# A change to a kernel

A Trainium2 kernel in raw Bass. Each change is traced through the code before it is run; then its result is given, and at the end why.

## The inputs

From the reference program:

~~~python
D_MODEL = 1024
BATCH = 1
SEQ = 512
DEPTH = 2
DEC_BATCH = 8
DEC_SEQ = 8
PAST_LEN = 4096
PAGE_SIZE = 128
CONV_WIDTH = 512
CONV_K = 3
RET_HEADS = 4
RET_DK = 128
RET_DV = 256
RET_QK_WIDTH = RET_HEADS * RET_DK
RET_V_WIDTH = RET_HEADS * RET_DV
RET_CHUNK = 128
MEM_LEN = 256
MEM_HEADS = 4
MEM_HEAD_DIM = 128
MEM_WIDTH = MEM_HEADS * MEM_HEAD_DIM
N_BRANCH = 3
D_FF = 4 * D_MODEL
ROPE_BASE = 10000.0
LN_EPS = 1e-5
GN_EPS = 1e-6
DEEPNORM_ALPHA = (2 * DEPTH) ** 0.25
DEEPNORM_BETA = (8 * DEPTH) ** -0.25
SPLITS = (CONV_WIDTH, CONV_WIDTH, CONV_WIDTH, RET_QK_WIDTH, RET_QK_WIDTH,
          RET_V_WIDTH, RET_V_WIDTH, MEM_WIDTH, N_BRANCH * D_MODEL)
IN_WIDTH = sum(SPLITS)
kernel_name = "hybrid_conv_retention_memory_deepnorm_step"
_drawn_inputs = setup_inputs
def setup_inputs(seed: int = 0) -> dict:
    key = jax.random.key(seed)
    ks = jax.random.split(key, 24)
    f32 = jnp.float32
    nrm = lambda k, shape, scale: jax.random.normal(k, shape, f32) * scale
    return {
        "x_prompt": nrm(ks[0], (BATCH, SEQ, D_MODEL), 1.0),
        "x_sample": nrm(ks[1], (DEC_BATCH, DEC_SEQ, D_MODEL), 1.0),
        "cache_mem_k": nrm(ks[2], (DEPTH, DEC_BATCH, MEM_LEN, MEM_HEADS, MEM_HEAD_DIM), 1.0),
        "cache_mem_v": nrm(ks[3], (DEPTH, DEC_BATCH, MEM_LEN, MEM_HEADS, MEM_HEAD_DIM), 1.0),
        "state_conv": nrm(ks[4], (DEPTH, DEC_BATCH, CONV_K - 1, CONV_WIDTH), 1.0),
        "state_ret": nrm(ks[5], (DEPTH, DEC_BATCH, RET_HEADS, RET_DK, RET_DV), RET_DK ** -0.5),
        "mem_prompt": nrm(ks[6], (BATCH, MEM_LEN, D_MODEL), 1.0),
        "w_in": nrm(ks[7], (DEPTH, D_MODEL, IN_WIDTH), D_MODEL ** -0.5),
        "b_gate": nrm(ks[8], (DEPTH, N_BRANCH * D_MODEL), 0.02),
        "conv_w": nrm(ks[9], (DEPTH, CONV_K, CONV_WIDTH), CONV_K ** -0.5),
        "ret_gn_g": 1.0 + nrm(ks[10], (DEPTH, RET_V_WIDTH), 0.02),
        "w_conv_out": nrm(ks[11], (DEPTH, CONV_WIDTH, D_MODEL), CONV_WIDTH ** -0.5),
        "w_ret_out": nrm(ks[12], (DEPTH, RET_V_WIDTH, D_MODEL), RET_V_WIDTH ** -0.5),
        "w_mem_out": nrm(ks[13], (DEPTH, MEM_WIDTH, D_MODEL), MEM_WIDTH ** -0.5),
        "w_out": nrm(ks[14], (DEPTH, D_MODEL, D_MODEL), DEEPNORM_BETA * D_MODEL ** -0.5),
        "w_mem_kv": nrm(ks[15], (DEPTH, D_MODEL, 2 * MEM_WIDTH), D_MODEL ** -0.5),
        "ln1_g": 1.0 + nrm(ks[16], (DEPTH, D_MODEL), 0.02),
        "ln1_b": nrm(ks[17], (DEPTH, D_MODEL), 0.02),
        "w_up": nrm(ks[18], (DEPTH, D_MODEL, D_FF), D_MODEL ** -0.5),
        "w_down": nrm(ks[19], (DEPTH, D_FF, D_MODEL), DEEPNORM_BETA * D_FF ** -0.5),
        "ln2_g": 1.0 + nrm(ks[20], (DEPTH, D_MODEL), 0.02),
        "ln2_b": nrm(ks[21], (DEPTH, D_MODEL), 0.02),
    }
def setup_inputs(seed=0):
    import zlib
    import numpy as np
    out = dict(_drawn_inputs(seed))
    spreads = {}
    factors = {'b_gate': 8.0, 'ret_gn_g': 8.0}
    for name, (base, spread) in spreads.items():
        noise = np.random.default_rng([zlib.crc32(name.encode()), seed]).standard_normal(out[name].shape)
        drawn = base * np.exp(spread * noise) if base else spread * noise
        out[name] = __import__('jax').numpy.asarray(drawn.astype(out[name].dtype))
    for name, factor in factors.items():
        out[name] = (out[name] * factor).astype(out[name].dtype)
    return out
~~~

## The kernel

This version passes the check below. Parts that the changes do not touch are left out, as marked.

~~~python
import numpy as np
import concourse.bass as bass
from concourse import mybir
F32 = mybir.dt.float32
F32R = mybir.dt.float32r
ALU = mybir.AluOpType
ACT = mybir.ActivationFunctionType
AX = mybir.AxisListType
DEPTH = 2
D = 1024
SEQ, NB, TS = 512, 8, 8
NS = NB * TS
N = NS + SEQ
HALF = N // 2
P = 128
KT = D // P
CW, H, DK, DV, ML = 512, 4, 128, 256, 256
CHUNK = 128
NCH = SEQ // CHUNK
ALPHA = (2 * DEPTH) ** 0.25
LN_EPS, GN_EPS = 1e-5, 1e-6
ATT_SCALE = P ** -0.5
RET_SCALE = DK ** -0.5
LOG_G = [float(np.log1p(-np.exp2(-5.0 - h))) for h in range(H)]
G_CHUNK = [float(np.exp(CHUNK * g)) for g in LOG_G]
G_TS = [float(np.exp(TS * g)) for g in LOG_G]
PAD = NB * (TS + 2) + SEQ + 2
C_CB, C_CC, C_CH, C_RQ, C_MQ, C_GATE = 0, 512, 1024, 1536, 4608, 5120
# ... lines 29 to 34 stand in the diff
K_SIN = K_COS + N
K_DMP = K_SIN + N
K_DMS = K_DMP + H * P
K_QDP = K_DMS + H * NS
K_QDS = K_QDP + H * P
# ... lines 40 to 47 stand in the diff
for _c in range(NCH):
    SIDE[0] += [("sc", _c), ("kv", _c)]
    SIDE[1] += [("kt", _c), ("kv", _c)]
    SIDE[2] += [("o", _c), ("ot", _c)]
    SIDE[3] += [("o", _c), ("ot", _c)]
SIDE[0] += [("sc", "s")] + [("kvs", _b) for _b in range(NB)]
SIDE[1] += [("kt", "s")] + [("kvs", _b) for _b in range(NB)]
SIDE[2] += [("oT", "s"), ("o", "s"), ("ot", "s")]
SIDE[3] += [("o", "s")]
for _h in range(H):
    for _b in (0, 1):
        SIDE[2 * (_h % 2) + _b] += [("qk", _h), ("pt", _h)] + [("pv", _h)] * (_b == 0)
SIDE[0] += [("qk", "s"), ("pt", "s")]
SIDE[1] += [("pv", "s")]
# ... lines 62 to 70 stand in the diff
def layers(nc, xT, memT, kT_cache, v_cache, conv_state, ret_state, w_in, w_conv_out, w_ret_out,
           w_mem_out, w_out, w_mem_kv, w_up, w_down, vectors, table,
           yT, kT_new, v_new, conv_new, ret_prompt, ret_sample):
    at = [(nc.sbuf_base + 31) // 32 * 32]
    def place(name, shape, dt, offset=None):
        size = 4 * int(np.prod(shape[1:]))
        if offset is None:
            offset, at[0] = at[0], at[0] + (size + 31) // 32 * 32
        return nc.alloc_sbuf_tensor_at(name, shape, dt, offset=offset)
# ... lines 80 to 84 left out
    x_hi = place("x_hi", [P, KT, N], F32R)
    x_lo = place("x_lo", [P, KT, N], F32R)
    a_bhi = here()
    b_hi = place("b_hi", [P, KT, N], F32R)
    a_blo = here()
    b_lo = place("b_lo", [P, KT, N], F32R)
# ... lines 91 to 99 left out
    S = place("S", [P, H, DV], F32, a_r + 8192)
    on = place("on", [P, H, DV], F32, a_r + 12288)
    prod = place("prod", [P, 512], F32, a_r + 16384)
    a_g = here()
# ... lines 104 to 109 left out
    def c_at(name, shape, dt, first):
        return place(name, shape, dt, a_c + 4 * first)
    qT = c_at("qT", [P, H, N], F32, 0)
    kT = c_at("kT", [P, H, N], F32, 2304)
    v = c_at("v", [P, 5, H * DV], F32, 4608)
    km = c_at("km", [P, H, ML], F32, 9728)
    vm = c_at("vm", [P, 2, CW], F32, 10752)
    s_in_c = c_at("s_in_c", [P, 2, H, DV], F32, 9728)
    mt_hi = c_at("mt_hi", [P, KT, ML], F32R, 0)
    mt_lo = c_at("mt_lo", [P, KT, ML], F32R, 2304)
    mt_raw = c_at("mt_raw", [P, KT, ML], F32, 4608)
    mq = c_at("mq", [P, H, N], F32, 0)
    cc = c_at("cc", [P, H, N], F32, 2304)
    pr = c_at("pr", [P, 2, 4, ML], F32, 4608)
    sT = c_at("sT", [P, 2, H, NS], F32, 4608)
    pT_s = c_at("pT_s", [P, 2, H, NS], F32, 5120)
    pr_s = c_at("pr_s", [P, H, ML], F32, 5632)
    pT = c_at("pT", [P, 2, SEQ], F32, 6656)
    kv_c = c_at("kv_c", [P, 2, 1024], F32, 7680)
    kv_z = c_at("kv_z", [P, 2, 1024], F32, 2304)
# ... lines 130 to 139 stand in the diff
    hist = place("hist", [P, H, NB, 2], F32)
    tail = place("tail", [P, H, 2 * (NB + 1)], F32)
    mx = place("mx", [P, 2, H], F32)
    nb = place("nb", [P, 2, H], F32)
    rs = place("rs", [P, 2, H], F32)
    ri = place("ri", [P, 2, H], F32)
    bst = place("bst", [P, H, 6], F32)
    mv = place("mv", [P, H, 2], F32)
# ... lines 148 to 157 stand in the diff
        return vec[:, i:i + 1]
    def s_in(b):
        return s_in_g[:, :, :] if b % 3 == 2 else s_in_c[:, b % 3, :, :]
    def kv_slot(i):
# ... lines 162 to 164 left out
    qb = nc.alloc_psum_tensor("qb", [P, 4, 512], F32)
    def pair(par):
        return gp[:, 2 * par:2 * par + 2, 0:HALF]
    def halves(ap):
        return ap.rearrange("p (a b) -> p a b", a=2)
    sem = nc.alloc_semaphore
# ... lines 171 to 176 left out
    side_full = [sem(f"side_full{i}") for i in range(4)]
    side_free = [sem(f"side_free{i}") for i in range(4)]
# ... lines 179 to 201 left out
    std_in = sem("std_in")
    b_ready = sem("b_ready")
    nb_ready = sem("nb_ready")
# ... lines 205 to 213 stand in the diff
    relu_in = sem("relu_in")
    hid_ready = sem("hid_ready")
    km_out, st_out, tail_out, y_out = sem("km_out"), sem("st_out"), sem("tail_out"), sem("y_out")
    def filled(eng, l, bank, tag):
        eng.wait_ge(side_full[bank], use(l, bank, tag))
    def drained(eng, l, bank, tag):
        eng.wait_ge(side_free[bank], use(l, bank, tag) + 1)
# ... lines 221 to 225 left out
    def _(sp):
        def load(l, t, slot, src):
            sp.wait_ge(split_done, l * TILES + t + 1)
            rows = src.shape[0] * src.shape[1] // P
            sp.dma_start(stage[:, slot, 0:rows * P].rearrange("p (k c) -> p k c", k=rows),
                         src.rearrange("l (k p) c -> p (l k) c", p=P)).then_inc(stage_full[slot], 16)
        def four(l, t, w, col, rows=slice(0, D)):
# ... lines 233 to 260 left out
        sp.wait_ge(km_out, 32 * DEPTH)
# ... lines 262 to 266 left out
    def _(pool):
        pool.sem_inc(split_done, RING)
        with pool.Fori(0, DEPTH * TILES // RING) as it:
            for s in range(RING):
                pool.wait_ge(tile_done, it * RING + s + 1)
                pool.wait_ge(stage_full[s], it * 16 + 16)
                pool.sem_inc(split_begun, 1)
                nc.gpsimd.tensor_scalar(w_hi[:, s, :], stage[:, s, :], 1.0, 1.0, ALU.mult, ALU.mult).then_inc(hi_done, 1)
                pool.wait_ge(hi_done, it * RING + s + 1)
                nc.gpsimd.tensor_tensor(w_lo[:, s, :], stage[:, s, :], w_hi[:, s, :].bitcast(F32),
                                        ALU.subtract).then_inc(split_done, 1)
    @block.tensor
    def _(pe):
        mm = nc.tensor.matmul
        pe.sem_inc(tile_done, RING)
# ... lines 282 to 294 left out
        def tiles_of(buf, first=None):
# ... lines 296 to 303 left out
        def take(l, bank, tag):
            pe.wait_ge(side_free[bank], use(l, bank, tag))
        def f32(out, lhsT, rhs, start=True, stop=True, shared=False):
            return mm(out, lhsT, rhs, start=start, stop=stop, **({"skip_group_check": True} if shared else {}))
# ... lines 308 to 312 left out
        with pe.Fori(0, DEPTH) as l:
# ... lines 314 to 316 left out
            with pe.Fori(0, 2) as j:
                for i in (0, 2):
                    pe.wait_ge(split_done, l * TILES + j * 4 + T_RV + i + 2 + RING)
                    for t in (1, 2, 3, 4, 0):
                        first = 0 if t == 0 else NS + (t - 1) * P
# ... lines 322 to 464 left out
            def qk(h):
                b0 = 2 * (h % 2)
                for bank in (0, 1):
# ... lines 468 to 471 left out
                    last.then_inc(side_full[b0 + bank], 1)
            def pt(h):
                b0 = 2 * (h % 2)
                pe.wait_ge(p_ready, l * 5 + h + 1)
                for m in (0, 1):
# ... lines 477 to 479 left out
                    last.then_inc(side_full[b0 + m], 1)
            def pv(h):
                b0 = 2 * (h % 2)
                drained(pe, l, b0, ("pt", h))
                drained(pe, l, b0 + 1, ("pt", h))
                for m in (0, 1):
                    last = f32(qb[:, b0, :], vm[:, m, h * P:(h + 1) * P], pT[:, m, :], start=(m == 0), stop=(m == 1))
                last.then_inc(side_full[b0], 1)
# ... lines 488 to 508 left out
            for b in range(NB):
# ... lines 510 to 517 left out
                last.then_inc(side_full[0] if b == NB - 1 else kv_used, 1)
            conv(10)
            drained(pe, l, 0, ("qk", "s"))
            for bank in (2, 3):
# ... lines 522 to 525 left out
                last.then_inc(side_full[bank], 1)
# ... lines 527 to 532 left out
            last.then_inc(side_full[0], 1)
            conv(12)
            drained(pe, l, 0, ("pt", "s"))
            take(l, 1, ("pv", "s"))
            for b in range(NB):
# ... lines 538 to 546 left out
                last.then_inc(side_full[1] if b == NB - 1 else kv_used, 1)
            conv(14, 15)
            with pe.Fori(0, 2) as j:
                for i in range(4):
                    product(l, j * 8 + T_AM + 16 + i, j * 4 + (T_AM + 16 + i) // 2, i, *X)
# ... lines 552 to 594 stand in the diff
        act_fn = nc.scalar.activation
        act.dma_start(table_sb[:, :], table).then_inc(table_in, 16)
        act.dma_start(r[:, :, :], xT.rearrange("(k p) n -> p k n", p=P)).then_inc(x_in, 16)
        def free_pair(ins, i):
            ins.then_inc(pair_free[i % 2], 1)
        def gate_tile(l, t, i, br, tile):
            tile_is_done(act, l, t)
            ins = act_fn(halves(gate[:, i, :]), pair(i % 2), ACT.Sigmoid, bias=vcol(V_BG + br * KT + tile))
            free_pair(ins, i)
        act.wait_ge(table_in, 16)
        with act.Fori(0, DEPTH) as l:
# ... lines 606 to 609 left out
            for i in range(8):
                tile_is_done(act, l, T_RQK + i)
                act.wait_ge(rot_done, l * 8 + i + 1)
                act_fn(halves(rot[:, i % 2, 0, :]), pair(i % 2), ACT.Copy)
                act_fn(halves(rot[0:64, i % 2, 1, :]), gp[64:128, 2 * (i % 2):2 * (i % 2) + 2, 0:HALF], ACT.Copy)
                act_fn(halves(rot[64:128, i % 2, 1, :]), gp[0:64, 2 * (i % 2):2 * (i % 2) + 2, 0:HALF],
                       ACT.Copy).then_inc(rot_in, 1)
                act.wait_ge(rot_in, l * 8 + i + 1)
                act.sem_inc(pair_free[i % 2], 1)
# ... lines 619 to 623 left out
            for i in range(4):
                cols = slice(i * 2 * P, (i + 1) * 2 * P)
                act.wait_ge(values_done, l * 4 + i + 1)
                act_fn(v[:, 1:5, cols], gp[:, 0:2, :].rearrange("p a (b c) -> p (a b) c", b=2), ACT.Copy).then_inc(v_ready, 1)
                act.wait_ge(v_ready, l * 8 + 2 * i + 1)
                act.sem_inc(pair_free[0], 1)
                tile_is_done(act, l, T_RV + 2 * i + 1)
                act_fn(v[:, 0, cols], gp[:, 2, 0:2 * P], ACT.Copy).then_inc(v_ready, 1)
                act.wait_ge(v_ready, l * 8 + 2 * i + 2)
                act.sem_inc(pair_free[1], 1)
            def sigmoid(i):
# ... lines 635 to 637 left out
                act_fn(halves(tmp[:, i % 2, :]), pair(i % 2), ACT.Sigmoid).then_inc(sig_in, 1)
            def root(c, p):
                act.wait_ge(var_in, l * 5 + c + 1)
                act_fn(sd[0:p, :], ve[0:p, :], ACT.Sqrt).then_inc(std_in, 1)
            act.wait_ge(vec_in, l * 16 + 16)
            act.wait_ge(rot_done, l * 8 + 8 + 2)
            for c in range(NCH):
# ... lines 645 to 647 left out
                for bank in (2, 3):
                    filled(act, l, bank, ("ot", c))
                    act_fn(oT[:, 4 * (bank - 2):4 * (bank - 1), NS + c * P:NS + (c + 1) * P],
                           qb[:, bank, :].rearrange("p (a b) -> p a b", a=4), ACT.Copy).then_inc(oT_ready, 1)
                    act.wait_ge(oT_ready, l * 8 + 2 * c + bank - 1)
                    act.sem_inc(side_free[bank], 1)
            drained(act, l, 0, ("kv", NCH - 1))
            drained(act, l, 1, ("kv", NCH - 1))
# ... lines 656 to 658 left out
            for b in range(NB):
                if b == 4:
                    gate_tile(l, T_RO + 1, 1, 1, 1)
                drained(act, l, 0, ("kvs", b))
                drained(act, l, 1, ("kvs", b))
# ... lines 664 to 671 left out
            drained(act, l, 1, ("kvs", NB - 1))
            drained(act, l, 2, ("oT", "s"))
# ... lines 674 to 681 left out
            for i in range(4):
                tile_is_done(act, l, T_KV + i)
                act_fn(km[:, i, :], gp[:, 2 * (i % 2), 0:ML], ACT.Copy).then_inc(km_ready, 1)
                act.wait_ge(km_ready, l * 8 + i + 1)
                act.sem_inc(pair_free[i % 2], 1)
            for i in (0, 2):
                tile_is_done(act, l, T_KV + 5 + i)
                for m in range(2):
                    act_fn(vm[:, m, i * P:(i + 2) * P], gp[:, 2 * m, 0:2 * P], ACT.Copy).then_inc(km_ready, 1)
                    act.wait_ge(km_ready, l * 8 + 4 + i + m + 1)
                    act.sem_inc(pair_free[m], 1)
            act.dma_start(kT_new[bass.ds(l, 1), :, :, :].rearrange("l p h m -> (l p) h m"), km[:, :, :]).then_inc(km_out, 16)
            act.dma_start(v_new[bass.ds(l, 1), :, :].rearrange("l (m p) c -> p (l m) c", p=P), vm[:, :, :]).then_inc(km_out, 16)
            for t0, buf, s in ((T_MQ, mq, mq_ready), (T_CC, cc, cc_in)):
                for i in range(4):
                    tile_is_done(act, l, t0 + i)
                    act_fn(halves(buf[:, i, :]), pair(i % 2), ACT.Copy).then_inc(s, 1)
                    act.wait_ge(s, l * 4 + i + 1)
                    act.sem_inc(pair_free[i % 2], 1)
# ... lines 701 to 719 left out
            def exps(n, banks, width, p, out):
                act.wait_ge(nb_ready, l * 5 + n + 1)
                for t in range(4):
                    ins = act_fn(out[0:p, t, :], qb[0:p, banks[t // 2], (t % 2) * ML:(t % 2 + 1) * ML], ACT.Exp,
                                 bias=nb[0:p, n % 2, t:t + 1], scale=ATT_SCALE, accum_out=rs[0:p, n % 2, t:t + 1])
                    if t % 2:
                        ins.then_inc(side_free[banks[t // 2]], 1)
# ... lines 727 to 729 left out
            def transposed(h):
                b0 = 2 * (h % 2)
                for m in range(2):
# ... lines 733 to 735 left out
                    act_fn(pT[:, m, :], qb[:, b0 + m, :], ACT.Copy).then_inc(side_free[b0 + m], 1)
# ... lines 737 to 758 left out
            filled(act, l, 0, ("pt", "s"))
            act_fn(pT_s[:, :, :, :].rearrange("p a b c -> p (a b c)"), qb[:, 0, :], ACT.Copy).then_inc(side_free[0], 1)
            for i in range(2 * KV_RING + 3, 2 * NB):
                cache_next(i)
            act.wait_ge(km_out, l * 32 + 32)
            act.wait_ge(tail_out, l * 16 + 16)
            for j in range(2):
                for i in range(4):
                    if i == 0:
# ... lines 768 to 785 stand in the diff
                    act_fn(x_hi[:, k, :], r[:, k, :], ACT.Identity, bias=vcol(b + k)).then_inc(xh_in, 1)
                for k in range(KT):
                    act.wait_ge(x_ready, l * 16 + 8 * x + 8 + k + 1)
                    ins = act_fn(r[:, k, :], r[:, k, :], ACT.Identity, bias=vcol(b + k))
                    if x == 0:
                        ins.then_inc(act_step, 1)
                        act.wait_ge(act_step, k + 1)
                        ins = act_fn(r[:, k, :], r[:, k, :], ACT.Copy, scale=ALPHA)
                    ins.then_inc(r_ready, 1)
            act.sem_clear(act_step)
            norm(0)
            with act.Fori(0, 4) as g:
                for i in range(8):
                    tile_is_done(act, l, g * 16 + T_FF + i)
                    act.wait_ge(hid_ready, l * 32 + g * 8 + i + 1)
                    act_fn(halves(relu[:, i % 2, :]), pair(i % 2), ACT.Relu).then_inc(relu_in, 1)
                    act.wait_ge(relu_in, l * 32 + g * 8 + i + 1)
                    act.sem_inc(pair_free[i % 2], 1)
# ... lines 804 to 806 left out
    def _(dve):
        vec_ = nc.vector
        steps = [0]
        def link(ins):
            steps[0] += 1
            ins.then_inc(dve_step, 1)
            dve.wait_ge(dve_step, steps[0])
# ... lines 814 to 816 left out
        for i in range(2):
            dve.sem_inc(pair_free[i], 1)
        for i in range(4):
            dve.sem_inc(side_free[i], 1)
        dve.sem_inc(rot_done, 2)
        dve.sem_inc(hid_ready, 2)
# ... lines 823 to 827 left out
        with dve.Fori(0, DEPTH) as l:
            dve.sem_clear(dve_step)
            steps[0] = 0
            for i in range(8):
# ... lines 832 to 835 left out
                vec_.tensor_tensor(dst, rot[:, i % 2, 0, :], rot[:, i % 2, 1, :], ALU.add).then_inc(rot_done, 1)
            def swish(i):
                dve.wait_ge(sig_in, l * 8 + i + 1)
                vec_.scalar_tensor_tensor(halves(sil[:, i, :]), pair(i % 2), vcol(V_GN + i), halves(tmp[:, i % 2, :]),
                                          ALU.mult, ALU.mult).then_inc(pair_free[i % 2], 1)
            dve.wait_ge(vec_in, l * 16 + 16)
            def group_norm(c, p, between=lambda: None):
                for h in range(H):
                    if h % 2 == 0:
                        filled(dve, l, 2 + h // 2, ("o", c))
                    ins = vec_.bn_stats(bst[0:p, h, :], qb[0:p, 2 + h // 2, (h % 2) * DV:(h % 2 + 1) * DV])
                link(ins)
                for h in range(H):
                    ins = vec_.bn_aggr(mv[0:p, h, :], bst[0:p, h, :])
                link(ins)
                vec_.tensor_scalar(ve[0:p, :], mv[0:p, :, 1], GN_EPS, None, ALU.add).then_inc(var_in, 1)
# ... lines 852 to 855 left out
                for h in range(H):
                    ins = vec_.tensor_scalar(on[0:p, h, :], qb[0:p, 2 + h // 2, (h % 2) * DV:(h % 2 + 1) * DV],
                                             mv[0:p, h, 0:1], rstd[0:p, h:h + 1], ALU.subtract, ALU.mult)
                    if h % 2:
                        ins.then_inc(side_free[2 + h // 2], 1)
            link(vec_.memset(S[:, :, :], 0.0))
            for c in range(NCH):
# ... lines 863 to 866 left out
                vec_.tensor_tensor(sc[:, :, :], qb[:, 0, :].rearrange("p (a b) -> p a b", a=H),
                                   const3(K_DMP, H, P), ALU.mult).then_inc(side_free[0], 1)
                filled(dve, l, 1, ("kt", c))
                vec_.tensor_tensor(kn[:, :].rearrange("p (a b) -> p a b", a=H), qb[:, 1, :].rearrange("p (a b) -> p a b", a=H),
                                   const3(K_KDP, H, 1).to_broadcast([P, H, P]), ALU.mult).then_inc(side_free[1], 1)
                swish(2 * c)
                def state():
                    for bank in (0, 1):
                        filled(dve, l, bank, ("kv", c))
                        for h in (2 * bank, 2 * bank + 1):
                            ins = vec_.scalar_tensor_tensor(S[:, h, :], S[:, h, :], G_CHUNK[h],
                                                            qb[:, bank, (h % 2) * DV:(h % 2 + 1) * DV], ALU.mult, ALU.add)
                        ins.then_inc(side_free[bank], 1)
                group_norm(c, P, between=state)
                swish(2 * c + 1)
                drained(dve, l, 1, ("kv", c))
            def gated(k):
# ... lines 884 to 888 left out
                split(b_hi[:, k, NS:N], b_lo[:, k, NS:N], t).then_inc(b_ready, 1)
            link(vec_.tensor_tensor(qd[:, :, 0:NS], qT[:, :, 0:NS], const3(K_QDS, H, NS), ALU.mult))
            filled(dve, l, 0, ("sc", "s"))
            vec_.tensor_tensor(sc[0:NS, :, 0:NS], qb[0:NS, 0, 0:H * NS].rearrange("p (a b) -> p a b", a=H),
                               const3(K_DMS, H, NS, NS), ALU.mult).then_inc(side_free[0], 1)
# ... lines 894 to 897 left out
            for b in range(NB):
# ... lines 899 to 903 left out
                if b >= 1:
                    state_of = b - 1
                    for bank in (0, 1):
                        filled(dve, l, bank, ("kvs", state_of))
                        for h in (2 * bank, 2 * bank + 1):
                            s = s_in(state_of)[:, h, :]
                            ins = vec_.scalar_tensor_tensor(s, s, G_TS[h], qb[:, bank, (h % 2) * DV:(h % 2 + 1) * DV],
# ... lines 911 to 913 left out
            for bank in (0, 1):
                filled(dve, l, bank, ("kvs", NB - 1))
                for h in (2 * bank, 2 * bank + 1):
                    s = s_in(NB - 1)[:, h, :]
                    ins = vec_.scalar_tensor_tensor(s, s, G_TS[h], qb[:, bank, (h % 2) * DV:(h % 2 + 1) * DV],
# ... lines 919 to 933 left out
            for j in range(2):
                for i in range(4):
                    tile_is_done(dve, l, T_RO + 8 * j + 4 + i)
                    vec_.tensor_tensor(halves(r[:, 4 * j + i, :]), pair(i % 2), halves(gate[:, i, :]),
                                       ALU.mult).then_inc(pair_free[i % 2], 1)
            dve.wait_ge(hist_in, l * 16 + 16)
            for i in range(4):
# ... lines 941 to 952 left out
                vec_.tensor_tensor(upr[:, 2 + HALF - NS:2 + SEQ], gp[:, b0 + 1, 0:HALF], c3[:, HALF:N],
                                   ALU.mult).then_inc(pair_free[i % 2], 1)
# ... lines 955 to 957 left out
                for w in range(3):
                    wc = vcol(V_CONV + 4 * w + i)
                    for dst, src in ((c3[:, 0:NS].rearrange("p (b t) -> p b t", b=NB), us[:, :, w:w + TS]),
                                     (c3[:, NS:N], upr[:, w:w + SEQ])):
                        if w == 0:
                            ins = vec_.tensor_scalar(dst, src, wc, None, ALU.mult)
                        else:
                            ins = vec_.scalar_tensor_tensor(dst, src, wc, dst, ALU.mult, ALU.add)
                    link(ins)
            for i in range(4):
                tile_is_done(dve, l, T_CB + i)
                vec_.tensor_tensor(halves(cc[:, i, :]), pair(i % 2), halves(cc[:, i, :]), ALU.mult).then_inc(pair_free[i % 2], 1)
                dve.wait_ge(pair_free[i % 2], l * (TILES // 2) + (T_CB + i) // 2 + 2)
                split(b_hi[:, i, :], b_lo[:, i, :], cc[:, i, :]).then_inc(z_ready, 1)
            def maxima(n, view, p):
                link(vec_.reduce_max(mx[0:p, n % 2, :], view, axis=AX.X))
                vec_.tensor_scalar(nb[0:p, n % 2, :], mx[0:p, n % 2, :], -ATT_SCALE, None, ALU.mult).then_inc(nb_ready, 1)
            def scores(b0, p):
                return qb[0:p, b0:b0 + 2, :].rearrange("p a (b c) -> p (a b) c", b=2)
            def normalise(n, buf, p):
                link(vec_.reciprocal(ri[0:p, n % 2, :], rs[0:p, n % 2, :]))
                for t in range(4):
                    ins = vec_.tensor_scalar(buf[0:p, t, :], buf[0:p, t, :], ri[0:p, n % 2, t:t + 1], None, ALU.mult)
                ins.then_inc(p_ready, 1)
# ... lines 982 to 985 left out
            def head_norm(h):
                for bank in (0, 1):
                    drained(dve, l, 2 * (h % 2) + bank, ("qk", h))
                normalise(h, pr[:, h % 2, :, :], P)
            def head_out(h):
# ... lines 991 to 993 left out
                vec_.tensor_tensor(b_lo[:, 4 + h, NS:N], qb[:, b0, :], b_hi[:, 4 + h, NS:N].bitcast(F32),
                                   ALU.subtract).then_inc(side_free[b0], 1)
            def branch_out(br, n):
                t, m, i = T_AM + 16 * br + 4 + n // 4 * 8 + n % 4, n, n % 4
                tile_is_done(dve, l, t)
                vec_.tensor_tensor(halves(tmp[:, i % 2, :]), pair(i % 2), halves(gate[:, i, :]),
                                   ALU.mult).then_inc(pair_free[i % 2], 1)
# ... lines 1001 to 1020 left out
            filled(dve, l, 0, ("qk", "s"))
            vec_.tensor_copy(sT[:, :, :, :].rearrange("p a b c -> p (a b c)"), qb[:, 0, :]).then_inc(side_free[0], 1)
            filled(dve, l, 2, ("sn", "s"))
            filled(dve, l, 3, ("sn", "s"))
            maxima(4, scores(2, NS), NS)
            drained(dve, l, 2, ("sn", "s"))
            drained(dve, l, 3, ("sn", "s"))
# ... lines 1028 to 1030 left out
            filled(dve, l, 1, ("pv", "s"))
            o4 = qb[:, 1, 0:H * NS].rearrange("p (a b) -> p a b", a=H)
            link(vec_.tensor_copy(b_hi[:, 4:8, 0:NS], o4))
            vec_.tensor_tensor(b_lo[:, 4:8, 0:NS], o4, b_hi[:, 4:8, 0:NS].bitcast(F32), ALU.subtract).then_inc(side_free[1], 1)
            branch_out(0, 6)
# ... lines 1036 to 1043 stand in the diff
                vec_.scalar_tensor_tensor(halves(r[:, m, :]), halves(x_hi[:, m, :].bitcast(F32)), ALPHA, pair(m % 2),
# ... lines 1045 to 1081 stand in the diff
            def group(g, first_step, last):
                n = [0]
                def glink(ins):
                    n[0] += 1
                    ins.then_inc(dve_step, 1)
                    dve.wait_ge(dve_step, first_step + n[0])
                for i in range(8):
                    dve.wait_ge(relu_in, l * 32 + g * 8 + i + 1)
                    t = relu[:, i % 2, :]
                    glink(vec_.tensor_tensor(t, t, t, ALU.mult))
                    glink(vec_.tensor_copy(b_hi[:, i, :], t))
                    vec_.tensor_tensor(b_lo[:, i, :], t, b_hi[:, i, :].bitcast(F32), ALU.subtract).then_inc(hid_ready, 1)
                dve.wait_ge(r_ready, l * 16 + 8)
                for m in range(KT):
                    tile_is_done(dve, l, g * 16 + T_FF + 8 + m)
# ... lines 1097 to 1114 stand in the diff
def state_loads(slot):
    return len(range(slot, NB, 3))
def kv_loads(slot):
    return len(range(slot, 2 * NB, KV_RING))
def shape_table():
    t = np.zeros((P, K_ALL), np.float32)
    pos = np.concatenate([np.tile(4096 + np.arange(TS), NB), np.arange(SEQ)]).astype(np.float32)
    inv = (10000.0 ** (-np.arange(64, dtype=np.float64) / 64)).astype(np.float32)
    ang = (pos[None, :] * inv[:, None]).astype(np.float32).astype(np.float64)
    t[:, K_COS:K_COS + N] = np.concatenate([np.cos(ang)] * 2)
    t[:, K_SIN:K_SIN + N] = np.concatenate([-np.sin(ang), np.sin(ang)])
# ... lines 1126 to 1132 left out
    t[:, K_QDP:K_QDP + H * P] = np.exp((np.arange(P)[None] + 1.0) * g[:, None]).reshape(1, -1)
    t[:, K_QDS:K_QDS + H * NS] = np.exp((np.arange(NS)[None] % TS + 1.0) * g[:, None]).reshape(1, -1)
    t[:, K_KDP:K_KDP + H] = np.exp((CHUNK - 1.0 - np.arange(P))[:, None] * g[None]) * RET_SCALE
    kd = np.exp((TS - 1.0 - np.arange(NS) % TS)[:, None, None] * g[None, None]) * RET_SCALE
# ... lines 1137 to 1143 stand in the diff
    from concourse.bass_utils import run_bass_kernel_spmd
    a = {k: np.asarray(x) for k, x in inputs.items()}
    c = np.ascontiguousarray
    def columns(x):
        return x.reshape(DEPTH, -1, P).transpose(0, 2, 1)
    ins = {
        "xT": c(np.concatenate([a["x_sample"].reshape(NS, D), a["x_prompt"].reshape(SEQ, D)]).T),
        "memT": c(a["mem_prompt"].reshape(ML, D).T),
# ... lines 1152 to 1156 left out
    for w in ("w_in", "w_conv_out", "w_ret_out", "w_mem_out", "w_out", "w_mem_kv", "w_up", "w_down"):
        ins[w] = c(a[w])
    ins["vectors"] = c(np.concatenate(
        [columns(a["b_gate"]), columns(a["ret_gn_g"]), columns(a["conv_w"].reshape(DEPTH, -1)), columns(a["ln1_g"]),
         columns(a["ln1_b"]), columns(a["ln2_g"]), columns(a["ln2_b"])], axis=2))
    ins["table"] = shape_table()
# ... lines 1163 to 1177 left out
~~~

## The check

Each version is built for the chip and then run in the instruction-level simulator with its race detector on. The run must end, and the outputs must be finite and agree with the reference within bounds. A version can fail by a data race, a semaphore race, a deadlock, NaN or inf, wrong values, a read of memory that it has not written, or a refusal by the build. The simulator fills memory that was never written with NaN and refuses most reads of bytes that still belong to an earlier tile.

## Change 1, to the kernel above

~~~diff
--- before.py
+++ after.py
@@ -29,6 +29,7 @@
 T_RQK, T_RV, T_RG, T_RO, T_KV, T_MQ, T_CC, T_CH, T_CB = 0, 8, 16, 24, 40, 48, 52, 56, 60
 T_AM, T_WO, T_FF, TILES = 64, 96, 104, 168
 KV_RING = 5
+SHIFT_TILES = 3
 RING = 4
 PIECE = KT * P
 K_COS = 0
@@ -40,8 +41,8 @@
 K_KDP = K_QDS + H * NS
 K_KDS = K_KDP + H
 K_ID = K_KDS + H * NB
-K_ONE = K_ID + P
-K_ALL = K_ONE + 1
+K_MEAN = K_ID + P
+K_ALL = K_MEAN + P
 V_BG, V_GN, V_CONV, V_LG1, V_LB1, V_LG2, V_LB2 = 0, 24, 32, 44, 52, 60, 68
 V_ALL = 76
 SIDE = [[], [], [], []]
@@ -62,9 +63,9 @@
 SIDE[2] += [("sn", "s")]
 SIDE[3] += [("sn", "s")]
 for _x in range(2):
-    SIDE[0] += [("sum", _x)]
-    SIDE[1] += [("mean", _x), ("rstd", _x)]
-    SIDE[2] += [("mean", _x), ("rstd", _x)]
+    SIDE[0] += [("shift", _x), ("mean", _x)]
+    SIDE[1] += [("shift", _x), ("mean", _x)]
+    SIDE[2] += [("sq", _x)]
     SIDE[3] += [("sq", _x)]
 def use(l, bank, tag):
     return l * len(SIDE[bank]) + SIDE[bank].index(tag) + 1
@@ -130,10 +131,11 @@
     kv_g = place("kv_g", [P, 1024], F32, a_g + 16 * N)
     m_hi = c_at("m_hi", [P, KT, N], F32R, 0)
     m_lo = c_at("m_lo", [P, KT, N], F32R, 4608)
-    sq = c_at("sq", [P, KT, N], F32, 0)
     relu = c_at("relu", [P, 2, N], F32, 0)
-    racc = c_at("racc", [P, N], F32, 9728)
-    row = c_at("row", [P, N], F32, 10304)
+    shift = c_at("shift", [P, N], F32, 9728)
+    racc, dacc, sqacc, var, inv = (place(n, [P, N], F32, a_g + 4 * N * i)
+                                   for i, n in enumerate(("racc", "dacc", "sqacc", "var", "inv")))
+    sq = place("sq", [P, 2, N], F32, a_g + 20 * N)
     table_sb = place("table_sb", [P, K_ALL], F32)
     vec = place("vec", [P, V_ALL], F32)
     tmp = place("tmp", [P, 2, N], F32)
@@ -148,10 +150,10 @@
     ve = place("ve", [P, H], F32)
     sd = place("sd", [P, H], F32)
     rstd = place("rstd", [P, H], F32)
-    st = place("st", [P, 4, 5], F32)
+    warm = place("warm", [P, 1], F32)
     assert at[0] <= nc.sbuf_usable_end, (at[0], nc.sbuf_usable_end)
     ident = table_sb[:, K_ID:K_ID + P]
-    ones = table_sb[:, K_ONE:K_ONE + 1]
+    per_d = table_sb[:, K_MEAN:K_MEAN + P]
     def const3(first, a, b, p=P):
         return table_sb[0:p, first:first + a * b].rearrange("p (a b) -> p a b", a=a)
     def vcol(i):
@@ -205,9 +207,13 @@
     p_ready = sem("p_ready")
     m_ready = sem("m_ready")
     sum_ready = sem("sum_ready")
+    shift_in = sem("shift_in")
     d_ready = sem("d_ready")
     sq_ready = sem("sq_ready")
-    lvar_in, lstd_in, lrs_ready = sem("lvar_in"), sem("lstd_in"), sem("lrs_ready")
+    sq_added = sem("sq_added")
+    rest_in = sem("rest_in")
+    lvar_in, lstd_in = sem("lvar_in"), sem("lstd_in")
+    centred = sem("centred")
     y1_ready = sem("y1_ready")
     xh_in = sem("xh_in")
     r_ready = sem("r_ready")
@@ -552,43 +558,41 @@
                 drained(pe, l, 1, ("pv", "s"))
                 for i in range(4):
                     product(l, j * 8 + T_AM + 20 + i, j * 4 + (T_AM + 20 + i) // 2, i, *Y, nk=4)
+            def average(tag, banks, *parts):
+                for n, (wait, rows) in enumerate(parts):
+                    wait()
+                    for half, bank in enumerate(banks):
+                        if n == 0:
+                            take(l, bank, tag)
+                        last = f32(qb[:, bank, 0:HALF], per_d, rows[:, half * HALF:(half + 1) * HALF],
+                                   start=(n == 0), stop=(n == len(parts) - 1))
+                        if n == len(parts) - 1:
+                            last.then_inc(side_full[bank], 1)
+            def norm_shift(x):
+                average(("shift", x), (0, 1), (lambda: pe.wait_ge(sum_ready, l * 4 + 2 * x + 1), racc))
+            def norm_stats(x):
+                average(("mean", x), (0, 1), (lambda: pe.wait_ge(sum_ready, l * 4 + 2 * x + 2), dacc),
+                        (lambda: pe.wait_ge(d_ready, l * 16 + 8 * x + 8), r[:, KT - 1, :]))
+                average(("sq", x), (2, 3), (lambda: pe.wait_ge(sq_added, l * 12 + 6 * x + 6), sqacc),
+                        (lambda: pe.wait_ge(sq_ready, l * 16 + 8 * x + 8), sq[:, (KT - 1) % 2, :]))
             for i in range(8):
+                if i == SHIFT_TILES + 1:
+                    norm_shift(0)
                 product(l, T_WO + i, (T_WO + i) // 2, i, *M,
                         wait_k=(lambda k: pe.wait_ge(m_ready, l * 8 + k + 1)) if i == 0 else None)
-            def norm_stats(x):
-                first = [0, 128, 256, 384, 448]
-                pe.wait_ge(sum_ready, l * 2 + x + 1)
-                take(l, 0, ("sum", x))
-                for t in range(5):
-                    last = f32(qb[:, 0, t:t + 1], racc[:, first[t]:first[t] + P], ones)
-                last.then_inc(side_full[0], 1)
-                def spread(tag, col):
-                    take(l, 1, tag)
-                    for t in range(4):
-                        last = f32(qb[:, 1, t * P:(t + 1) * P], st[:, col, t:t + 1].to_broadcast([P, P]), ident)
-                    last.then_inc(side_full[1], 1)
-                    take(l, 2, tag)
-                    f32(qb[:, 2, 0:NS], st[:, col, 4:5].to_broadcast([P, P]),
-                        ident[:, P - NS:P]).then_inc(side_full[2], 1)
-                drained(pe, l, 0, ("sum", x))
-                spread(("mean", x), 0)
-                take(l, 3, ("sq", x))
-                for k in range(KT):
-                    pe.wait_ge(sq_ready, l * 16 + 8 * x + k + 1)
-                    for t in range(5):
-                        last = f32(qb[:, 3, t:t + 1], sq[:, k, first[t]:first[t] + P], ones,
-                                   start=(k == 0 and t == 0), stop=(k == KT - 1 and t == 4), shared=True)
-                last.then_inc(side_full[3], 1)
-                pe.wait_ge(lrs_ready, l * 2 + x + 1)
-                spread(("rstd", x), 3)
             norm_stats(0)
-            with pe.Fori(0, 4) as g:
+            def mlp(g, last):
                 for i in range(8):
                     product(l, g * 16 + T_FF + i, g * 8 + (T_FF + i) // 2, i, *X,
                             wait_k=(lambda k: pe.wait_ge(x_ready, l * 16 + 8 + k + 1)) if i == 0 else None)
                 for i in range(8):
+                    if last and i == SHIFT_TILES + 1:
+                        norm_shift(1)
                     product(l, g * 16 + T_FF + 8 + i, g * 8 + (T_FF + 8 + i) // 2, i, *B,
                             wait_k=(lambda k: pe.wait_ge(hid_ready, l * 32 + g * 8 + k + 1 + 2)) if i == 0 else None)
+            with pe.Fori(0, 3) as g:
+                mlp(g, False)
+            mlp(3, True)
             norm_stats(1)
     @block.scalar
     def _(act):
@@ -768,18 +772,24 @@
                         act.wait_ge(pair_free[1], l * (TILES // 2) + (T_AM + 8 + 8 * j + 7) // 2 + 2)
                     gate_tile(l, T_AM + 16 + 8 * j + i, i, 2, 4 * j + i)
             def norm(x):
-                def spread(tag):
-                    filled(act, l, 1, tag)
-                    act_fn(row[:, 0:SEQ], qb[:, 1, :], ACT.Copy).then_inc(side_free[1], 1)
-                    filled(act, l, 2, tag)
-                    act_fn(row[:, SEQ:N], qb[:, 2, 0:NS], ACT.Copy).then_inc(side_free[2], 1)
-                spread(("mean", x))
+                for bank in (0, 1):
+                    filled(act, l, bank, ("shift", x))
+                act_fn(halves(shift[:, :]), qb[:, 0:2, 0:HALF], ACT.Copy, scale=KT / SHIFT_TILES).then_inc(shift_in, 1)
+                act.wait_ge(shift_in, l * 2 + x + 1)
+                for bank in (0, 1):
+                    act.sem_inc(side_free[bank], 1)
                 for k in range(KT):
                     act.wait_ge(d_ready, l * 16 + 8 * x + k + 1)
-                    act_fn(sq[:, k, :], r[:, k, :], ACT.Square).then_inc(sq_ready, 1)
+                    if k >= 2:
+                        act.wait_ge(sq_added, l * 12 + 6 * x + max(1, k - 2))
+                    act_fn(sq[:, k % 2, :], r[:, k, :], ACT.Square).then_inc(sq_ready, 1)
+                    if k == KT - 2:
+                        act_fn(warm[:, :], per_d[:, 0:1], ACT.Sqrt)
+                for bank in (0, 1):
+                    filled(act, l, bank, ("mean", x))
+                act_fn(halves(shift[:, :]), qb[:, 0:2, 0:HALF], ACT.Square).then_inc(rest_in, 1)
                 act.wait_ge(lvar_in, l * 2 + x + 1)
-                act_fn(st[:, 2, :], st[:, 1, :], ACT.Sqrt).then_inc(lstd_in, 1)
-                spread(("rstd", x))
+                act_fn(var[:, :], var[:, :], ACT.Sqrt).then_inc(lstd_in, 1)
                 b = (V_LB1, V_LB2)[x]
                 for k in range(KT):
                     act.wait_ge(y1_ready, l * 16 + 8 * x + k + 1)
@@ -1036,8 +1046,54 @@
             branch_out(0, 7)
             for n in range(KT):
                 branch_out(1, n)
-            dve.wait_ge(km_out, l * 32 + 32)
             dve.wait_ge(m_ready, l * 8 + 8)
+            def statistics(x, m, link):
+                d0, s0, q0 = l * 16 + 8 * x, l * 4 + 2 * x, l * 12 + 6 * x
+                def centre(k):
+                    vec_.tensor_tensor(r[:, k, :], r[:, k, :], shift[:, :], ALU.subtract).then_inc(d_ready, 1)
+                def add(k):
+                    dve.wait_ge(d_ready, d0 + k + 1)
+                    ins = vec_.tensor_tensor(dacc[:, :], dacc[:, :], r[:, k, :], ALU.add)
+                    if k == KT - 2:
+                        ins.then_inc(sum_ready, 1)
+                    else:
+                        link(ins)
+                def add_square(k):
+                    dve.wait_ge(sq_ready, d0 + k + 1)
+                    if k > 1:
+                        dve.wait_ge(sq_added, q0 + k - 1)
+                    vec_.tensor_tensor(sqacc[:, :], sq[:, 0, :] if k == 1 else sqacc[:, :], sq[:, k % 2, :],
+                                       ALU.add).then_inc(sq_added, 1)
+                if m == 1:
+                    link(vec_.tensor_tensor(racc[:, :], r[:, 0, :], r[:, 1, :], ALU.add))
+                elif m == 2:
+                    vec_.tensor_tensor(racc[:, :], racc[:, :], r[:, 2, :], ALU.add).then_inc(sum_ready, 1)
+                elif m == 3:
+                    dve.wait_ge(shift_in, l * 2 + x + 1)
+                    dve.wait_ge(sum_ready, s0 + 1)
+                    for k in range(SHIFT_TILES):
+                        centre(k)
+                    link(vec_.scalar_tensor_tensor(dacc[:, :], shift[:, :], -float(SHIFT_TILES), racc[:, :],
+                                                   ALU.mult, ALU.add))
+                elif m == 4:
+                    centre(3)
+                    centre(4)
+                    add(3)
+                    add(4)
+                    add_square(1)
+                elif m == 5:
+                    centre(5)
+                    add_square(2)
+                    add(5)
+                    add_square(3)
+                    add_square(4)
+                elif m == 6:
+                    centre(6)
+                    add_square(5)
+                    add(6)
+                    add_square(6)
+                elif m == 7:
+                    centre(7)
             for m in range(KT):
                 t = T_WO + m
                 tile_is_done(dve, l, t)
@@ -1045,37 +1101,42 @@
                                           ALU.mult, ALU.add).then_inc(pair_free[m % 2], 1)
                 dve.wait_ge(pair_free[m % 2], l * (TILES // 2) + t // 2 + 2)
                 link(vec_.scalar_tensor_tensor(r[:, m, :], x_lo[:, m, :].bitcast(F32), ALPHA, r[:, m, :], ALU.mult, ALU.add))
-                if m == 0:
-                    link(vec_.tensor_copy(racc[:, :], r[:, 0, :]))
-                elif m < KT - 1:
-                    link(vec_.tensor_tensor(racc[:, :], racc[:, :], r[:, m, :], ALU.add))
-                else:
-                    vec_.tensor_tensor(racc[:, :], racc[:, :], r[:, m, :], ALU.add).then_inc(sum_ready, 1)
+                statistics(0, m, link)
             def norm(x):
-                filled(dve, l, 0, ("sum", x))
-                vec_.tensor_scalar(st[:, 0, :], qb[:, 0, 0:5], -1.0 / D, None, ALU.mult).then_inc(side_free[0], 1)
-                drained(dve, l, 1, ("mean", x))
-                drained(dve, l, 2, ("mean", x))
-                for k in range(KT):
-                    vec_.tensor_tensor(r[:, k, :], r[:, k, :], row[:, :], ALU.add).then_inc(d_ready, 1)
-                filled(dve, l, 3, ("sq", x))
-                link(vec_.tensor_scalar(st[:, 1, :], qb[:, 3, 0:5], 1.0 / D, LN_EPS, ALU.mult, ALU.add))
-                dve.sem_inc(side_free[3], 1)
-                dve.sem_inc(lvar_in, 1)
+                rest = qb[:, 0:2, 0:HALF]
+                def centre(k):
+                    ins = vec_.tensor_tensor(halves(r[:, k, :]), halves(r[:, k, :]), rest, ALU.subtract)
+                    ins.then_inc(centred, 1)
+                for bank in (0, 1):
+                    filled(dve, l, bank, ("mean", x))
+                dve.wait_ge(sq_ready, l * 16 + 8 * x + 8)
+                centre(0)
+                for bank in (2, 3):
+                    filled(dve, l, bank, ("sq", x))
+                dve.wait_ge(rest_in, l * 2 + x + 1)
+                vec_.scalar_tensor_tensor(halves(var[:, :]), qb[:, 2:4, 0:HALF], LN_EPS, halves(shift[:, :]),
+                                          ALU.add, ALU.subtract).then_inc(lvar_in, 1)
+                dve.wait_ge(lvar_in, l * 2 + x + 1)
+                for bank in (2, 3):
+                    dve.sem_inc(side_free[bank], 1)
+                centre(1)
                 dve.wait_ge(lstd_in, l * 2 + x + 1)
-                vec_.reciprocal(st[:, 3, :], st[:, 2, :]).then_inc(lrs_ready, 1)
-                drained(dve, l, 1, ("rstd", x))
-                drained(dve, l, 2, ("rstd", x))
+                link(vec_.reciprocal(inv[:, :], var[:, :]))
                 g, b = ((V_LG1, V_LB1), (V_LG2, V_LB2))[x]
                 def low(k):
                     dve.wait_ge(xh_in, l * 16 + 8 * x + k + 1)
                     vec_.scalar_tensor_tensor(x_lo[:, k, :], r[:, k, :], vcol(b + k), x_hi[:, k, :].bitcast(F32),
                                               ALU.add, ALU.subtract).then_inc(x_ready, 1)
                 for k in range(KT):
-                    vec_.scalar_tensor_tensor(r[:, k, :], r[:, k, :], vcol(g + k), row[:, :], ALU.mult,
+                    if k >= 2:
+                        centre(k)
+                    dve.wait_ge(centred, l * 16 + 8 * x + k + 1)
+                    vec_.scalar_tensor_tensor(r[:, k, :], r[:, k, :], vcol(g + k), inv[:, :], ALU.mult,
                                               ALU.mult).then_inc(y1_ready, 1)
                     if k:
                         low(k - 1)
+                for bank in (0, 1):
+                    dve.sem_inc(side_free[bank], 1)
                 low(KT - 1)
             norm(0)
             base = steps[0]
@@ -1097,18 +1158,13 @@
                     vec_.tensor_tensor(halves(r[:, m, :]), halves(r[:, m, :]), pair(m % 2), ALU.add).then_inc(pair_free[m % 2], 1)
                     if last:
                         dve.wait_ge(pair_free[m % 2], l * (TILES // 2) + g * 8 + (T_FF + 8 + m) // 2 + 2)
-                        if m == 0:
-                            glink(vec_.tensor_copy(racc[:, :], r[:, 0, :]))
-                        elif m < KT - 1:
-                            glink(vec_.tensor_tensor(racc[:, :], racc[:, :], r[:, m, :], ALU.add))
-                        else:
-                            vec_.tensor_tensor(racc[:, :], racc[:, :], r[:, m, :], ALU.add).then_inc(sum_ready, 1)
+                        statistics(1, m, glink)
                 return n[0]
             with dve.Fori(0, 3) as g:
                 per = group(g, g * 16 + base, False)
                 assert per == 16
-            group(3, base + 3 * per, True)
-            steps[0] = base + 3 * per + per + KT - 1
+            n_last = group(3, base + 3 * per, True)
+            steps[0] = base + 3 * per + n_last
             norm(1)
             dve.wait_ge(x_ready, l * 16 + 24)
     block_cm.__exit__(None, None, None)
@@ -1137,7 +1193,7 @@
     own = (np.arange(NS)[:, None] // TS == np.arange(NB)[None])[:, :, None]
     t[:NS, K_KDS:K_KDS + H * NB] = (kd * own).reshape(NS, -1)
     t[:, K_ID:K_ID + P] = np.eye(P)
-    t[:, K_ONE] = 1.0
+    t[:, K_MEAN:K_MEAN + P] = 1.0 / D
     return t
 def kernel(**inputs):
     import concourse.bacc as bacc
~~~

### Trace

1. The diff, hunk by hunk.
- Constants: `SHIFT_TILES = 3`; `K_ONE` (1 column) becomes `K_MEAN` (128 columns of 1/1024).
- `SIDE`: per x, banks 0 and 1 carry `shift`, `mean`; banks 2 and 3 carry `sq`.
- SBUF: `shift` at float 9728 of the c region; `racc, dacc, sqacc, var, inv` at `a_g + 4*N*i`; two-slot `sq` at `a_g + 20*N`; `row` and `st` go, `warm` comes.
- Semaphores: `shift_in, sq_added, rest_in, centred` added; `lrs_ready` removed.
- PE: `average`, `norm_shift`, `norm_stats`; group 3 of the MLP is unrolled.
- ACT: `norm` copies the shift, squares into two slots, squares the rest, takes a root.
- DVE: `statistics` runs inside the residual loops, `norm` is new, the `km_out` wait is dropped, and step counting changes.
- Table: the mean columns are filled.

2. Values. `shift` is 8/3 of the sum of three tiles over 1024, the mean of 384 features. `dacc` starts as racc - 3*shift = d0+d1+d2. `add` runs for k = 3, 4, 5, 6 and PE adds `r[:, KT - 1, :]`, so all eight enter. The squares: `add_square(1)` takes sq0+sq1, k = 2..6 follow, and PE adds slot (7)%2 = 1. Then var = E[d²] + eps - rest², and r loses `rest` in `centre`. The algebra is right.

3. Does ACT overwrite a `sq` slot too early? Its wait is `q0 + max(1, k - 2)`. At k=2 and k=3 the value is 1, and `add_square(1)` has read both slots. At k=4 it is 2, where slot 0 was read by `add_square(2)`. At k=7 it is 5, where slot 1 was read by `add_square(5)`. PE waits for 6 and for `sq_ready` 8. Counts are 6 per x and 12 per layer. `dve.wait_ge(sq_added, q0 + k - 1)` also orders the accumulator's own read-after-write. Closed.

4. `sum_ready`: m=2 gives 1 and `add(6)` gives 2, so 4 per layer; PE waits for +1 and +2. `d_ready` gives 8 per x. `add(3)` waits for d0+4 after `centre(3)` and `centre(4)` are issued by the one in-order DVE queue. At m=3 the wait on `sum_ready` s0+1 covers the write of `racc` before it is read. Closed.

5. Can the shift exchange deadlock? DVE at m=3 waits `shift_in`. PE sends tiles 0..3, then `norm_shift` before tile 4, needing only `sum_ready` from m=2. ACT reaches `norm(0)` once the gates are done, which precedes DVE finishing `branch_out`. In the last MLP group ACT has finished its eight relus before tile 8 is done. The m=3 tile is issued before the shift matmuls, so DVE gets there. No cycle.

6. Side counts. `take` waits for `side_free` at use(...), with one initial token. ACT gives a token to each of banks 0 and 1 for `shift`; DVE gives one each for `mean` after waiting on all eight `centred` values and on `rest_in`. Banks 2 and 3 get theirs after `dve.wait_ge(lvar_in, ...)`. One increment per listed use, and each later increment follows the next fill. Closed.

7. Matmul groups. Each of the two banks receives its own start=True, then stop=True; output is 288 columns, 1152 bytes, inside a bank. Interleaving over two banks clears nobody's bits. `per_d` is 128×128 fp32 in SBUF, written with the table. Legal.

8. Step numbers. `statistics` adds links at m=1 (1), m=3 (1), m=4 (2), m=5 (1), so group 3 returns 16+5 = 21. `steps[0] = base + 3 * per + n_last` matches, and the reciprocal waits for one more. The first three groups still return 16.

9. The dropped `km_out` wait. `shift` overlays `km` (floats 9728 to 10304), whose DMA store may be in flight. The only writer of `shift` is ACT, which executes `act.wait_ge(km_out, l * 32 + 32)` before `norm`. `racc` has left that region. `m_hi` and `m_lo` end at 9216. Closed.

10. The a_g region. racc..var match four N-float rows of `gate`; its last readers are DVE's `branch_out`, before the `m_ready` wait. `inv` lies on `kv_g`, whose PE readers finished before `pv`,`s`. `sq` extends to a_g + 16128 bytes. The end of the region and `s_in_g` stand in omitted lines, so this part cannot be settled. Next-layer writers on ACT follow the `y1_ready` waits. Net permanent growth is about 0.4 KiB.

11. The r tiles in `norm`. DVE `centre(0)` overwrites r[0]; ACT's square of it is covered by `sq_ready` +8. r[7] is read by PE for the mean, covered by `filled(..., ("mean", x))`. `inv` is read after the linked reciprocal, and each `y1` waits on its own `centred`. Closed. `warm` reads 1/1024 and is never read.

12. Who reads PSUM banks 0 and 1 after the mean is filled? ACT: `filled(act, l, bank, ("mean", x))`, then `act_fn(halves(shift[:, :]), qb[:, 0:2, 0:HALF], ACT.Square).then_inc(rest_in, 1)`. DVE: `filled(dve, l, bank, ("mean", x))`, `sq_ready` 8, `centre(0)`, with `rest = qb[:, 0:2, 0:HALF]`. Is one ordered behind the other? DVE's `rest_in` wait comes only after `centre(0)`. `sq_ready` 8 is incremented by the square of k=7, the instruction before that ACT read. ACT waits for nothing that `centre(0)` increments. So no edge exists in either direction.

13. Do they meet in time? PE needs `d_ready` 8 for the mean, and ACT's last square needs the same value. When both are done, ACT starts the rest square and DVE starts `centre(0)` over the same 2×288 columns and all 128 partitions. Overlap is the natural schedule. The bytes are only read, so no stale value follows from ordering. The Trainium skill's PSUM page, however, counts a ScalarE read against a VectorE read of one bank and quadrant as `PSUM_COLLISION`, with wrong data for the readers. `centre(1)` and later come after `rest_in`, so only `centre(0)` is exposed, once per norm.

14. Are other new accesses exposed likewise? For shift, only ACT reads banks 0 and 1. For sq, only DVE reads banks 2 and 3, while PE has finished both. `shift` in SBUF is rewritten by ACT after `sq_ready` 8, itself after every `centre` with `shift` through `d_ready`; the m=3 scaled read was linked. Closed.

15. Weighing. Counts, algebra, slot reuse and deadlock checks all close. One fault remains: the unordered pair on banks 0 and 1, first met at `norm(0)` of layer 0. It is a bank conflict and not a byte hazard, so a detector that looks at bytes alone would let it through; the omitted region bound is a lesser doubt. The forecast is a PSUM bank conflict between ACT's rest square and DVE's `centre(0)`, held with limited confidence.

Verdict before the run: it fails with a data race (chance of passing: 44 in 100).

### Result

The version failed with a data race.

~~~text
PsumBankConflict: PSUM bank conflict (core 0): DVE READ(qb) and the earlier Activation READ(qb) both use PSUM bank 4, partitions 0-31, and nothing orders them: the earlier instruction is Activation instruction #174 and engine DVE is only synchronized with Activation instructions through #173.
Prior Instruction I-8584 : ACT Activation wait:S[side_full1]>=R[Activation_tmp_8581] out=[dt.float32@shift_94_set:[[576, 128], [1, 576]]] in=[dt.float32@qb_set:[[2048, 128], [512, 2], [1, 288]], 0, 1, 0] func=ActivationFunctionType.Square  update:S[rest_in]++1
Current Instruction I-10023 : DVE TensorTensor wait:S[sq_ready]>=R[DVE_tmp_10020] out=[dt.float32@r_59_set:[[4608, 128], [1, 576]]] in=[dt.float32@r_59_set:[[4608, 128], [1, 576]], dt.float32@qb_set:[[2048, 128], [512, 2], [1, 288]]] op=AluOpType.subtract  update:S[centred]++1
~~~

## Trying a fix

Steps 12 and 13 found it: I-8584 (Activation instruction #174) is the rest square that raises `rest_in`, and I-10023 is `centre(0)`, ordered only through #173. PSUM bank 4 is `qb` bank 0. The wait on `rest_in` must precede `centre(0)`; moving it there supplies the edge.

~~~diff
--- before.py
+++ after.py
@@ -1111,8 +1111,8 @@
                     filled(dve, l, bank, ("mean", x))
                 dve.wait_ge(sq_ready, l * 16 + 8 * x + 8)
+                dve.wait_ge(rest_in, l * 2 + x + 1)
                 centre(0)
                 for bank in (2, 3):
                     filled(dve, l, bank, ("sq", x))
-                dve.wait_ge(rest_in, l * 2 + x + 1)
                 vec_.scalar_tensor_tensor(halves(var[:, :]), qb[:, 2:4, 0:HALF], LN_EPS, halves(shift[:, :]),
                                           ALU.add, ALU.subtract).then_inc(lvar_in, 1)
~~~

Every DVE read of `qb` banks 0 and 1 in `norm` now follows ACT's completed square. That square needs only the two mean fills and nothing that `centre(0)` raises, so no cycle appears. All counts and the space total stay as they were. What remains is a hidden second fault, mainly in the reused a_g region, whose other tenants stand partly in left-out lines; the printed orderings around it hold, so passing is likely. Chance of passing: 86 in 100.

The patched version passed the check.

The pass confirms the order between the two readers; the patched version was not run on a chip. The patch cures the fault and gives up the overlap of `centre(0)` with ACT's rest square. "must precede" is too strong: ACT waiting on `centred` before its square would also order them. "needs only the two mean fills" omits ACT's earlier waits on `d_ready` and `sq_added`. "PSUM bank 4 is `qb` bank 0" is likely, but rests on left-out allocation.

## Why change 1 failed

The Trainium skill's PSUM page gives the deciding rule: accesses by two engines to one PSUM bank and quadrant need an order, reads against reads included. Before the change, ACT alone read the spread banks, into `row`, and DVE waited for both to be `drained` before it read `row` in SBUF.

A chip is exposed too. The page measures ScalarE-read with VectorE-read as `PSUM_COLLISION`, with mostly wrong data for the readers, when the streams overlap.

The trace in hindsight. The cause was right. Steps 12 and 13 decided it, and both hold.

Step 10 rested on omitted lines for the region's end and `s_in_g`; the patched version, which keeps that layout, passed the simulator, so that doubt is settled for the check. Its words that the readers of `kv_g` finished before `pv`,`s` are wrong, as far as the printed ring shows: the last eight of the 16 loads, which that product reads, pass through all five slots, so `kv_g` is read in it. Nothing breaks, because DVE waits for the fill of `pv`,`s` before `inv` is written and before it raises the `d_ready` that ACT's writes of `sq` wait for. Step 5's "needing only `sum_ready` from m=2" omits the two `take` waits on `side_free`, which step 6 counts. The same pass fits the counts and the absence of deadlock in steps 3 to 8.

To carry over. When a change lets ScalarE and VectorE both access one PSUM bank and quadrant, even only to read, check that one engine's access is ordered after the other's completion. The matmul's fill semaphore and an increment from the instruction before the read do not order two readers.
